# A change to a kernel

A Trainium2 kernel in raw Bass. Each change is traced through the code before it is run; then its result is given, and at the end why.

## The inputs

From the reference program:

~~~python
D_MODEL = 1024
BATCH = 1
SEQ = 256
DEPTH = 1
DEC_BATCH = 1
DEC_SEQ = 1024
PAST_LEN = 128
N_META = 16
D_MIX = D_MODEL
D_POOL = D_MIX // 4
POOL_WINDOWS = (2, 4, 8, 16)
N_POOL_GROUPS = len(POOL_WINDOWS)
D_POOL_GROUP = D_POOL // N_POOL_GROUPS
D_MLSTM = D_MIX - D_POOL
N_HEADS = 4
HEAD_DIM = D_MLSTM // N_HEADS
CHUNK = 64
CONV_K = 3
N_GATE = 4 * N_HEADS
N_IN = D_POOL + 4 * D_MLSTM + N_GATE
N_EXPERTS = 16
CAPACITY_FACTOR = 2
D_FF = D_MODEL
EPS = 1e-6
NEG = -1e30
kernel_name = "hybrid_pool_mlstm_ec_encoder"
_drawn_inputs = setup_inputs
def setup_inputs(seed: int = 0) -> dict:
    key = jax.random.key(seed)
    ks = jax.random.split(key, 20)
    f32 = jnp.float32
    nrm = lambda k, s, sc: jax.random.normal(k, s, f32) * sc
    gate_base = jnp.array([0.0, 0.0, 3.0, 3.0], f32)[None, :, None]
    return {
        "x_prompt": nrm(ks[0], (BATCH, SEQ, D_MODEL), 1.0),
        "x_sample": nrm(ks[1], (DEC_BATCH, DEC_SEQ, D_MODEL), 1.0),
        "meta_tokens": nrm(ks[2], (N_META, D_MODEL), 1.0),
        "norm1_g": 1.0 + nrm(ks[3], (DEPTH, D_MODEL), 0.02),
        "w_in": nrm(ks[4], (DEPTH, D_MODEL, N_IN), D_MODEL ** -0.5),
        "conv_w": nrm(ks[5], (DEPTH, CONV_K, 2 * D_MLSTM), CONV_K ** -0.5),
        "conv_b": nrm(ks[6], (DEPTH, 2 * D_MLSTM), 0.01),
        "gate_b": gate_base + nrm(ks[7], (DEPTH, 4, N_HEADS), 0.3),
        "pool_w": nrm(ks[8], (DEPTH, N_POOL_GROUPS, D_POOL_GROUP, D_POOL_GROUP), D_POOL_GROUP ** -0.5),
        "pool_scale": 1.0 + nrm(ks[9], (DEPTH, D_POOL), 0.02),
        "mh_norm_g": 1.0 + nrm(ks[10], (DEPTH, D_MLSTM), 0.02),
        "w_out": nrm(ks[11], (DEPTH, D_MIX, D_MODEL), D_MIX ** -0.5),
        "norm2_g": 1.0 + nrm(ks[12], (DEPTH, D_MODEL), 0.02),
        "w_router": nrm(ks[13], (DEPTH, D_MODEL, N_EXPERTS), D_MODEL ** -0.5),
        "w_gate": nrm(ks[14], (DEPTH, N_EXPERTS, D_MODEL, D_FF), D_MODEL ** -0.5),
        "w_up": nrm(ks[15], (DEPTH, N_EXPERTS, D_MODEL, D_FF), D_MODEL ** -0.5),
        "w_down": nrm(ks[16], (DEPTH, N_EXPERTS, D_FF, D_MODEL), D_FF ** -0.5),
        "final_g": 1.0 + nrm(ks[17], (D_MODEL,), 0.02),
    }
def setup_inputs(seed=0):
    import zlib
    import numpy as np
    out = dict(_drawn_inputs(seed))
    spreads = {}
    factors = {'norm1_g': 3.059,
     'conv_b': 37.131,
     'pool_scale': 4.212,
     'mh_norm_g': 11.78,
     'norm2_g': 3.659,
     'final_g': 8.214}
    for name, (base, spread) in spreads.items():
        noise = np.random.default_rng([zlib.crc32(name.encode()), seed]).standard_normal(out[name].shape)
        drawn = base * np.exp(spread * noise) if base else spread * noise
        out[name] = __import__('jax').numpy.asarray(drawn.astype(out[name].dtype))
    for name, factor in factors.items():
        out[name] = (out[name] * factor).astype(out[name].dtype)
    return out
~~~

## The kernel

This version passes the check below. Parts that the changes do not touch are left out, as marked.

~~~python
import math
import numpy as np
import concourse.bass as bass
from concourse import mybir
from concourse.alu_op_type import AluOpType as ALU
from contextlib import ExitStack
F32 = mybir.dt.float32
BF16 = mybir.dt.bfloat16
U32 = mybir.dt.uint32
ACT = mybir.ActivationFunctionType
AX = mybir.AxisListType
P = 128
D = 1024
KT = D // P
N_META = 16
SEQ_P, SEQ_S = 256, 1024
BOUND = N_META + SEQ_P
LEN = BOUND + N_META + SEQ_S
NT = -(-LEN // P)
# ... lines 20 to 25 stand in the diff
HD = 192
PAIR = 2 * HD
VW = HD + 1
NE = 16
Y_W = D_POOL + PAIR
CAP_P, CAP_S = 2 * 272 // NE, 2 * 1040 // NE
# ... lines 32 to 35 left out
LN_SCALE = math.log(HD ** -0.5)
ORDER_X = (1, 3, 0, 2) + tuple(range(4, NT))
ORDER_B = tuple(range(BT, NT)) + tuple(range(BT))
SPLIT = 7
STEP_A, STEP_B = SPLIT - BT, NT - BT
CHUNKS = ((0, 512), (512, 1024), (1024, LEN))
BW = 32
NR = BW + 4
def layout():
    o, at = {}, 0
    for name, n in (("hT", KT * T), ("qT", 3 * T), ("kT", 3 * 1424), ("og", NT * PAIR), ("v", NT * 2 * VW + 2),
                    ("Cb", NT * 3 * VW + 1), ("W", 2 * KT * PAIR), ("Z", 1424), ("negM", T), ("E", 512),
                    ("Pm", 512), ("inter", 4 * VW), ("num", 4 * VW), ("kw", 2 * PAIR), ("Cf", 3 * VW + 1),
                    ("hh", 2 * PAIR), ("mhg", PAIR), ("q1h", T + 16), ("pw", 2 * P), ("junk", HD)):
# ... lines 50 to 53 left out
def bank_plan():
# ... lines 55 to 60 left out
    for p in range(2):
# ... lines 62 to 67 left out
        else:
            keys += [("vo", p, i, 1) for i in range(NT)]
# ... lines 70 to 90 left out
    plan, used = {}, [0, 0, 0]
    for n, key in enumerate(keys):
        used[n % 3] += 1
        plan[key] = (n % 3, used[n % 3])
# ... lines 95 to 104 left out
def encoder_program(nc, x_prompt, x_sample, meta, g1, w_in, conv_w, conv_b, gate_b, pool_w, pool_scale,
                    mh_g, w_out, g2, w_router, w_gate, w_up, w_down, final_g, rcount, y_all):
    plan, off = bank_plan(), layout()
# ... lines 108 to 112 left out
    with ctx:
# ... lines 114 to 117 left out
        arena = sb("arena", [P, off["end"]])
        def area(name, n, parts=P, shift=0):
            a = off[name] + shift if isinstance(name, str) else name + shift
            return arena[0:parts, a:a + n]
# ... lines 122 to 131 left out
        ps = [ctx.enter_context(nc.psum_tensor(f"bank{b}", [P, 512], F32)) for b in range(8)]
        hT = area("hT", KT * T).rearrange("p (k t) -> p k t", k=KT)
# ... lines 134 to 137 left out
        og = area("og", NT * PAIR).rearrange("p (i h d) -> p i h d", i=NT, h=2)
# ... lines 139 to 141 left out
        RING_E = 5
        decay = [[area("W", 512, shift=((0, 3328)[p]) + s * 512).rearrange("p (q t) -> p q t", q=4) for s in range(RING_E)] for p in range(2)]
        Wb = [area("W", KT * PAIR, shift=s * KT * PAIR).rearrange("p (k n) -> p k n", k=KT) for s in range(2)]
        Z = area("Z", 1424)
# ... lines 146 to 153 left out
        OGW = PAIR + 16
        Wo = area("W", KT * OGW).rearrange("p (k n) -> p k n", k=KT)
# ... lines 156 to 163 left out
        own_gates = area("Z", NT * 2 * NR).rearrange("p (i r n) -> p i r n", i=NT, r=2)
# ... lines 165 to 175 left out
        wout = area(0, KT * D).rearrange("p (k n) -> p k n", k=KT)
        wout_in = sem("wout_in")
        junk_b = area(47 * D, D)
        full = [sem(f"bank{b}_full") for b in range(8)]
        free = [sem(f"bank{b}_free") for b in range(8)]
# ... lines 181 to 204 left out
        o0_full, o0_free, o0_open = sem("o0_full"), sem("o0_free"), sem("o0_open")
# ... lines 206 to 221 left out
        def multiplied(eng, key):
            b, k = plan[key]
            eng.wait_ge(full[b], k)
        def read_out(eng, key):
            b, k = plan[key]
            eng.wait_ge(free[b], k)
# ... lines 228 to 242 left out
        x_t = [area("W", D, shift=2 * Y_W + s * D) for s in range(2)]
        yT_t, x2, t_t, tT_t = ([slab(2 * n + s) for s in range(2)] for n in range(4))
# ... lines 245 to 281 left out
        PARTS = ((BT, SPLIT), (SPLIT, NT), (0, BT))
        AF_TILES = ((BT, BT + 4), (BT + 4, SPLIT), (SPLIT, NT), (0, BT))
        RANGES = ((REAL[1][0], SPLIT * P, 0), (SPLIT * P, LEN, RANK_S))
# ... lines 285 to 292 left out
        def load_x3(sp, n):
# ... lines 294 to 296 left out
            for p0, src in x_rows[i]:
                sp.dma_start(x_t[n % 2][p0:p0 + src.shape[0], :], src).then_inc(x3_in[n % 2], 16)
        def x3_count(n):
            return 16 * sum(len(x_rows[ORDER_B[a]]) for a in range(n % 2, n + 1, 2))
        with nc.Block() as block:
            @block.sync
            def _(sp):
                w_view = w_in[0].rearrange("(k p) n -> p k n", p=P)
                def load_w(n):
# ... lines 306 to 310 left out
                    to = (Wo[:, :, 0:w], Wu)[n] if n < 2 else Wb[n % 2][:, :, :]
                    sp.dma_start(to, w_view[:, :, c:c + w]).then_inc(w_slot_in[n % 2], 16)
# ... lines 313 to 317 left out
                def load_x(i):
                    if i == NT - 1:
                        sp.wait_ge(x_clear, 1)
                    for p0, src in x_rows[i]:
                        sp.dma_start(xin[i][p0:p0 + src.shape[0], :], src).then_inc(x_in[i], 16)
# ... lines 323 to 326 left out
                sp.dma_start(Wo[:, :, PAIR:OGW], w_view[:, :, 3328:3344]).then_inc(gw_in, 16)
# ... lines 328 to 344 left out
                sp.dma_start(mhg, mh_g[0:1, 0:PAIR].to_broadcast([P, PAIR])).then_inc(mhg_in, 16)
                load_w(2)
                for j in range(2):
# ... lines 348 to 351 left out
                    for g in range(2):
                        sp.dma_start(rc_t[64 * g:64 * g + 64, :], rcount[2 * j + g:2 * j + g + 1, :].to_broadcast([64, LEN + GAP])).then_inc(params_in, 16)
                for n in range(3, len(w_blocks)):
# ... lines 355 to 361 left out
                    if n == 3:
                        sp.wait_ge(rows_ready, 1)
                        for d in range(2):
                            sp.dma_start(neg_d[:, 2 - 2 * d:4 - 2 * d, :], negM[d * BW:d * BW + 4, :]).then_inc(rows_out_d, 16)
# ... lines 366 to 371 left out
                    if n == 6:
                        sp.wait_ge(og_ready, NT)
                        sp.dma_start(mhg, mh_g[0:1, PAIR:D_ML].to_broadcast([P, PAIR])).then_inc(mhg_in, 16)
                        sp.wait_ge(y_scaled, 1)
                        sp.dma_start(y_d[:, D_POOL:D_POOL + PAIR].rearrange("(i p) n -> p i n", p=P),
                                     area("og", NT * PAIR).rearrange("p (i n) -> p i n", i=NT)).then_inc(y_out, 16)
# ... lines 378 to 381 left out
                sp.dma_start(wout, w_out[0].rearrange("(k p) n -> p k n", p=P)).then_inc(wout_in, 16)
# ... lines 383 to 392 left out
            def _(pool):
# ... lines 394 to 419 left out
                for j in range(2):
# ... lines 421 to 431 left out
                    st.do(pool.tensor_tensor(mixed[j][:, BOUND:LEN], weighed[:, BOUND + GAP:], U[j][:, BOUND + 2 * GAP:UW - GAP], ALU.subtract))
                    st.settle()
                    pool.sem_inc(mixed_ready, 1)
                def mask_decay(p, i):
                    pool.wait_ge(decay_in[i % RING_E], 16 * (p * len(range(i % RING_E, NT, RING_E)) + i // RING_E + 1))
                    to = decay[p][i % RING_E].rearrange("p (d h) t -> p d h t", d=2)
                    pool.tensor_tensor(to, to, masks[:, 1 if i == BT else 0, :, :].unsqueeze(2).to_broadcast([P, 2, 2, P]),
                                       ALU.add).then_inc(decay_masked, 1)
                for p in range(2):
                    for i in range(NT):
                        if p:
                            read_out(pool, ("vo", p, i, 1))
# ... lines 444 to 446 left out
                        pool.tensor_tensor(og[:, i, :, :], og[:, i, :, :],
# ... lines 448 to 450 left out
                    for i in range(NT):
# ... lines 452 to 455 left out
                        pool.tensor_tensor(og[:, i, :, :], og[:, i, :, :], hh[:, i % 2, :, :], ALU.mult).then_inc(y_raw, 1)
# ... lines 457 to 460 left out
                    ogf = area("og", NT * PAIR).rearrange("p (n d) -> p n d", d=HD)
                    pool.tensor_tensor(ogf, ogf, ss_h[:, :].unsqueeze(2).to_broadcast([P, 2 * NT, HD]), ALU.mult).then_inc(y_scaled, 1)
            @block.scalar
            def _(act):
                st = Steps(act, act_step)
                def evac(key, out, src, func=ACT.Copy, **kw_):
# ... lines 467 to 472 stand in the diff
                    src = ps[6 + i % 2]
# ... lines 474 to 479 stand in the diff
                                              src[:, PAIR + 8 * r:PAIR + 8 * r + 8].rearrange("p (d n) -> p d n", d=2), ACT.Copy)
                    last.then_inc(o0_free, 1)
                act.wait_ge(eps_set, 1)
                st.do(act.activation(small[:, 93:94], small[:, 94:95], ACT.Sqrt))
                for i in range(NT):
                    tile = ORDER_X[i]
# ... lines 486 to 498 left out
                def apart(out, first, gap, b, lo, hi):
                    if lo < BOUND:
                        act.activation(out[:, first + lo:first + BOUND], ps[b][:, 0:BOUND - lo], ACT.Copy)
                    at = max(lo, BOUND)
                    return act.activation(out[:, first + gap + at:first + gap + hi], ps[b][:, at - lo:hi - lo], ACT.Copy)
# ... lines 504 to 509 left out
                for j in range(2):
                    for c, (lo, hi) in enumerate(CHUNKS):
                        b, k = plan[("u", j, c)]
                        act.wait_ge(full[b], k)
                        if j == 0 and c == 0:
                            act.wait_ge(zeroed, 3)
                        apart(U[j], GAP, GAP, b, lo, hi).then_inc(free[b], 1)
                def rows_out(out, src, func, **kw_):
                    st.do(act.activation(out[0:BW, :], src[0:BW, :], func, **kw_))
                    st.do(act.activation(out[BW:NR, :], src[BW:NR, ::-1], func, **kw_))
                def gate_rows_first():
                    act.wait_ge(rows_dve, 2)
                    for lo_p, hi_p, rev in ((0, BW, slice(None)), (BW, NR, slice(None, None, -1))):
# ... lines 523 to 533 left out
                def conv_centre(p, w, j):
# ... lines 535 to 539 left out
                    for c, (lo, hi) in enumerate(CHUNKS):
                        b, k = plan[("qk", p, w, j, c)]
                        act.wait_ge(full[b], k)
                        if n == 0 and c == 0:
                            act.wait_ge(zeroed, 4)
                        apart(Z, 1, 1, b, lo, hi).then_inc(free[b], 1)
                    act.wait_ge(free[b], k)
# ... lines 547 to 551 left out
                def silu(p, w, j):
# ... lines 553 to 560 left out
                    else:
                        act.activation(qkT[w][:, j, 0:LEN], qkT[w][:, j, 0:LEN], ACT.Silu).then_inc(silu_done, 1)
                def weigh_keys(key, p, i, d, n):
                    b, k = plan[key]
                    act.wait_ge(full[b], k)
                    if n >= 2:
                        multiplied(act, state_key[n - 2])
                    for h in range(2):
                        r = row(d, 2 * p + h)
                        last = act.activation(kw[:, n % 2, h, :], ps[b][:, h * HD:(h + 1) * HD], ACT.Copy, scale=cols[:, i, 1, r:r + 1])
                    last.then_inc(free[b], 1)
# ... lines 572 to 590 left out
                for p in range(2):
                    for w in range(2):
                        for j in range(3):
# ... lines 594 to 598 left out
                                    wd = min(512, T - lo)
                                    evac(("po", n // 3, n % 3), ypool[n // 3][:, lo:lo + wd], lambda b, wd=wd: b[:, 0:wd])
                            silu(p, w, j)
                            if (p, w, j) == (0, 0, 1):
                                for i in range(NT):
                                    evac(("rc", i), cols[:, i, :, :], lambda b: b[:, 0:4 * NR].rearrange("p (a n) -> p a n", a=4))
# ... lines 605 to 612 stand in the diff
                        act.activation(o_gate, o_gate, ACT.Sigmoid).then_inc(o0_open, 1)
                        read_out(act, ("sp",))
                    for i in range(NT):
# ... lines 616 to 621 stand in the diff
                        weigh_keys(("kb", p, i), p, i, 1, n)
                        n += 1
                    decays(p, 0, p * NT)
                    for i in range(NT):
                        if i + 1 < NT:
                            weigh_keys(("kf", p, i), p, i, 0, n)
                            n += 1
                        m = p * NT + i
                        if m:
                            act.wait_ge(free[7], m)
                        for half in range(2):
                            if i == EMPTY[half]:
                                continue
                            act.wait_ge(full[4 + half], carried(half, m) + 1)
                            for hd in range(2):
                                q = 2 * half + hd
                                r = row(ORDER[q][0], 2 * p + hd)
                                last = act.activation(inter[:, q, :], ps[4 + half][:, hd * VW:(hd + 1) * VW], ACT.Copy,
                                                      scale=cols[:, i, 0, r:r + 1])
                            last.then_inc(free[4 + half], 1)
# ... lines 642 to 644 left out
                            square_hh(p, i - 1)
                    square_hh(p, NT - 1)
                    act.wait_ge(ms_ready, p + 1)
                    act.activation(ss_h[:, :], ss_h[:, :], ACT.Sqrt).then_inc(rms_ready, 1)
            @block.vector
            def _(dve):
# ... lines 651 to 656 stand in the diff
                st.do(dve.memset(small[:, 95:96], LN_SCALE))
                def move_xT(i):
                    multiplied(dve, ("x", i, 1))
                    b = plan[("x", i, 1)][0]
                    dve.tensor_copy(hT[:, 4:8, tile_cols(ORDER_X[i])], ps[b][:, :].rearrange("p (k t) -> p k t", k=4)).then_inc(free[b], 1)
                def move_gates(i):
                    tile = ORDER_X[i]
                    b, k = plan[("gt", i)]
                    dve.wait_ge(full[b], k)
                    src = ps[b][0:NR, 0:2 * P].rearrange("p (r t) -> p r t", r=2)
                    st.do(dve.tensor_copy(R01[0:BW, :, tile_cols(tile)], src[0:BW, :, :]))
                    dve.tensor_copy(R01[BW:NR, :, tile_cols(NT - 1 - tile)], src[BW:NR, :, ::-1]).then_inc(free[b], 1)
                for i in range(NT):
# ... lines 670 to 676 left out
                    dve.scalar_tensor_tensor(xn[i % 2], xin[ORDER_X[i]], small[:, 48 + i:49 + i], g1b, ALU.mult, ALU.mult).then_inc(xn_done, 1)
# ... lines 678 to 699 left out
                st.do(dve.tensor_scalar(R[0], R[0], gb[:, 0:1], None, ALU.add))
                st.do(dve.tensor_scalar(R[1], R[1], gb[:, 1:2], None, ALU.add))
# ... lines 702 to 737 left out
                st.do(dve.tensor_tensor(tiles(R[6]), tiles(R[0]), R[4][:, P - 1:T:P].unsqueeze(2).to_broadcast([NR, NT, P]), ALU.subtract))
# ... lines 739 to 743 left out
                def outer_taps(p, w, j):
# ... lines 745 to 747 left out
                    for n_tap, c0 in ((0, ct), (2, 24 + ct)):
                        for n_seq, (lo, hi) in enumerate(REAL):
                            o = qkT[w][:, j, lo:hi]
                            st.do(dve.scalar_tensor_tensor(o, Z[:, lo + n_seq + n_tap:hi + n_seq + n_tap], par[:, c0:c0 + 1], o, ALU.mult, ALU.add))
                        st.settle()
                    dve.sem_inc(taps_done, 1)
                    if n in (0, 3):
                        st.do(dve.memset(qkT[w][:, :, LEN:T], 0.0))
                        st.settle()
                def update_state(new, old, k0, k1, p, d, i):
                    for j in range(3):
                        b, k = plan[k0 if j < 2 else k1]
                        if j != 1:
                            dve.wait_ge(full[b], k)
                        a = (p * 2 + d) * 3 + j
                        c = (j % 2) * VW
                        last = dve.scalar_tensor_tensor(new[:, j, :], old[:, j, :], spc[:, a, i:i + 1], ps[b][:, c:c + VW], ALU.mult, ALU.add)
                        if j == 0:
                            st.do(last)
                        else:
                            last.then_inc(free[b], 1)
                    dve.wait_ge(free[b], k)
                for p in range(2):
                    for w in range(2):
                        for j in range(3):
                            outer_taps(p, w, j)
                            if (p, w, j) == (0, 0, 0):
                                dve.wait_ge(mixed_ready, 2)
                                dve.memset(q1h[0:64, :], 0.0).then_inc(zeroed, 1)
# ... lines 777 to 782 stand in the diff
                        dve.wait_ge(free[b], k)
                    st.do(dve.memset(Cf[:, :, :], 0.0))
                    st.settle()
                    for i in range(NT - 1, 0, -1):
                        update_state(Cb[:, i - 1, :, :], Cb[:, i, :, :], ("cb0", p, i), ("cb1", p, i), p, 1, i)
                    for i in range(NT):
                        m = p * NT + i
                        dve.wait_ge(decay_taken, m + 1)
                        b, k = plan[("S", p, i)]
                        dve.wait_ge(full[b], k)
                        if m:
                            dve.wait_ge(full[7], m)
                        S = ps[b][:, 0:2 * P].rearrange("p (h t) -> p h t", h=2).unsqueeze(1).to_broadcast([P, 2, 2, P])
                        e4 = E.rearrange("p (d h t) -> p d h t", d=2, h=2)
                        dve.tensor_tensor(Pm.rearrange("p (d h t) -> p d h t", d=2, h=2), S, e4, ALU.mult).then_inc(free[b], 1)
                        if i + 1 < NT:
                            update_state(Cf, Cf, ("cf0", p, i), ("cf1", p, i), p, 0, i)
                        for half in range(2):
                            dve.wait_ge(full[6 + half], m + 1)
                            q = slice(2 * half, 2 * half + 2)
                            own = ps[6 + half][:, 0:2 * VW].rearrange("p (q d) -> p q d", q=2)
                            if i == EMPTY[half]:
                                dve.tensor_copy(num[:, q, :], own).then_inc(free[6 + half], 1)
                            else:
                                dve.wait_ge(free[4 + half], carried(half, m) + 1)
                                dve.tensor_tensor(num[:, q, :], own, inter[:, q, :], ALU.add).then_inc(free[6 + half], 1)
                        dve.wait_ge(free[7], m + 1)
                        den = num[:, :, HD]
# ... lines 811 to 821 left out
                        for h in range(2):
                            st.do(dve.tensor_scalar(hh[:, i % 2, h, :], num[:, h, 0:HD], small[:, 8 + h:9 + h], None, ALU.mult))
                        st.settle()
                        for h in range(2):
                            st.do(dve.scalar_tensor_tensor(hh[:, i % 2, h, :], num[:, 2 + h, 0:HD], small[:, 10 + h:11 + h],
                                                           hh[:, i % 2, h, :], ALU.mult, ALU.add))
# ... lines 828 to 830 left out
                    dve.tensor_scalar(ss_h[:, :], ss_h[:, :], 1.0 / HD, EPS, ALU.mult, ALU.add).then_inc(ms_ready, 1)
                    dve.wait_ge(rms_ready, p + 1)
                    dve.reciprocal(ss_h[:, :], ss_h[:, :]).then_inc(rs_ready, 1)
            @block.tensor
            def _(pe):
                def bank(key):
                    b, k = plan[key]
# ... lines 838 to 843 stand in the diff
                        read_out(pe, ("x", i, h))
                    if i == 0:
                        pe.wait_ge(w_slot_in[0], 16)
# ... lines 847 to 854 stand in the diff
                    b = bank(("gt", i))
                    for r in range(2):
                        last = pe.transpose(ps[b][0:NR, r * P:(r + 1) * P], gtok[:, ORDER_X[i], r * NR:(r + 1) * NR], ident[:, :])
                    last.then_inc(full[b], 1)
                pe.wait_ge(ident_done, 1)
                for i in range(NT):
                    pe.wait_ge(xn_done, i + 1)
                    for h in range(2):
# ... lines 863 to 866 left out
                        last.then_inc(full[b], 1)
# ... lines 868 to 876 left out
                pe.transpose(ps[b][:, 0:48], prow[0:48, :], ident[0:48, 0:48]).then_inc(full[b], 1)
                pe.wait_ge(w_slot_in[1], 16)
                for j in range(2):
                    for c, (lo, hi) in enumerate(CHUNKS):
                        b = bank(("u", j, c))
                        for k in range(KT):
                            last = pe.matmul(ps[b][:, 0:hi - lo], Wu[:, k, j * P:(j + 1) * P], hT[:, k, lo:hi], start=k == 0, stop=k == KT - 1)
                        last.then_inc(full[b], 1)
                def state_products(k0, k1, p, i, n, d):
# ... lines 886 to 890 left out
                    pe.matmul(ps[b0][0:64, VW:2 * VW], kwf[:, P:HD], v[:, i, 0, :], start=True, stop=True)
                    pe.matmul(ps[b0][64:P, VW:2 * VW], kwf[:, HD:2 * P], v[:, i, 1, :], start=True, stop=True).then_inc(full[b0], 1)
                    b1 = bank(k1)
                    pe.matmul(ps[b1][:, 0:VW], kwf[:, 2 * P:3 * P], v[:, i, 1, :], start=True, stop=True).then_inc(full[b1], 1)
# ... lines 895 to 897 left out
                def transpose_keys(key, i):
                    b = bank(key)
                    for j in range(3):
                        last = pe.transpose(ps[b][:, j * P:(j + 1) * P], kT[:, j, tile_cols(i)], ident[:, :])
                    last.then_inc(full[b], 1)
                def tokens_by_block(p, w, nb):
# ... lines 904 to 909 stand in the diff
                def gate_columns():
                    pe.wait_ge(rows_ready, 1)
                    for i in range(NT):
                        b = bank(("rc", i))
                        for n, rr in enumerate((R[1], R[2], R[3], R[5])):
                            last = pe.transpose(ps[b][:, n * NR:(n + 1) * NR], rr[:, tile_cols(i)], ident[0:NR, 0:NR])
                        last.then_inc(full[b], 1)
                    b = bank(("sp",))
                    for pp in range(2):
                        for d in range(2):
                            for j in range(3):
                                a = ((pp * 2 + d) * 3 + j) * NT
                                for h in ((0,), (0, 1), (1,))[j]:
                                    parts = slice(0, P) if j != 1 else slice(64 * h, 64 * h + 64)
                                    n = P if j != 1 else 64
                                    r = row(d, 2 * pp + h)
                                    last = pe.matmul(ps[b][parts, a:a + NT], ident[0:NR, r:r + 1].to_broadcast([NR, n]),
                                                     S1[:, :], start=True, stop=True)
                    last.then_inc(full[b], 1)
                pe.wait_ge(masks_done, 1)
                for p in range(2):
                    for w in range(2):
                        nb = 2 + 3 * p + w * (1 + p)
                        pe.wait_ge(w_slot_in[nb % 2], 16 * (nb // 2 + 1))
                        for j in range(3):
                            if (p, w, j) == (0, 0, 2):
                                gate_columns()
                            for c, (lo, hi) in enumerate(CHUNKS):
                                b = bank(("qk", p, w, j, c))
                                for k in range(KT):
                                    last = pe.matmul(ps[b][:, 0:hi - lo], Wb[nb % 2][:, k, j * P:(j + 1) * P], hT[:, k, lo:hi],
                                                     start=k == 0, stop=k == KT - 1)
                                last.then_inc(full[b], 1)
                        if w == 0 and p:
                            tokens_by_block(p, 1, 6)
                        if p == 0 and w == 0:
                            pe.wait_ge(pw_ready, 1)
                            for j in range(2):
                                pe.wait_ge(mixed_ready, j + 1)
                                src = mixed[j]
                                for g in range(3):
                                    b = bank(("po", j, g))
                                    for a in range(4 * g, min(4 * g + 4, NT)):
                                        c = (a - 4 * g) * P
                                        last = pe.matmul(ps[b][:, c:c + P], src[:, tile_cols(a)], pw[:, j, :], start=True, stop=True)
                                    last.then_inc(full[b], 1)
# ... lines 956 to 959 left out
                    pe.wait_ge(free[b], k)
# ... lines 961 to 966 left out
                    for i in range(NT):
# ... lines 968 to 973 left out
                        last.then_inc(full[b], 1)
                        if i + 1 < NT:
                            transpose_keys(("kf", p, i), i)
                        for half, d in ((0, 1), (1, 0)):
                            if i == EMPTY[half]:
                                continue
                            if carried(half, m):
                                pe.wait_ge(free[4 + half], carried(half, m))
# ... lines 982 to 987 left out
                            last.then_inc(full[4 + half], 1)
# ... lines 989 to 992 left out
                        for half in range(2):
                            if m:
                                pe.wait_ge(free[6 + half], m)
# ... lines 996 to 999 left out
                            last.then_inc(full[6 + half], 1)
        with nc.Block() as block:
            @block.sync
            def _(sp):
                def load_expert(s):
                    sp.dma_start(ring[s], expert_source(s, slice(0, 1))).then_inc(slot_in[s], 16)
                for n in range(NT):
# ... lines 1007 to 1016 left out
                    sp.dma_start(acc_d[i * P:(i + 1) * P, :], x2[n % 2]).then_inc(x2_out[n % 2], 16)
# ... lines 1018 to 1040 left out
            def _(act):
                st = Steps(act, sem("act_step_b"))
                def move(key, out, parts=P, w=512):
                    multiplied(act, key)
                    act.activation(out, ps[plan[key][0]][0:parts, 0:w], ACT.Copy).then_inc(free[plan[key][0]], 1)
# ... lines 1046 to 1048 left out
                def exponentials(part):
                    lo, hi = PARTS[part]
                    act.wait_ge(soft_dve, part + 1)
                    act.activation(L[:, lo:hi, :], L[:, lo:hi, :], ACT.Exp).then_inc(soft_act, 1)
                def affinities(g):
                    lo, hi = AF_TILES[g]
                    src = ps[plan[("af", g)][0]]
                    if g == 0:
                        act.wait_ge(af_blank, 1)
                        multiplied(act, ("af", g))
                        act.activation(AF_two[32:TWO, LATE + lo * P:LATE + BOUND], src[0:NE, 0:BOUND - lo * P], ACT.Copy)
                    if g < 3:
                        move(("af", g), AF[:, lo * P:hi * P], NE, (hi - lo) * P)
                        return
                    multiplied(act, ("af", g))
                    b = plan[("af", g)][0]
                    act.activation(AF_two[32:TWO, LATE:LATE + hi * P], src[0:NE, 0:hi * P], ACT.Copy).then_inc(free[b], 1)
                halves("yT", 0, yT_t)
                for n in range(NT + 1):
                    if n:
                        halves("tT", n - 1, tT_t)
                    if n + 1 < NT:
                        halves("yT", n + 1, yT_t)
                    if n:
                        move(("lg", n - 1), L[:, ORDER_B[n - 1], :], P, NE)
# ... lines 1074 to 1077 left out
                    if n < NT:
# ... lines 1079 to 1081 left out
                        st.do(act.activation(junk_b, x2[n % 2], ACT.Square, accum_out=small[:, n:n + 1]))
# ... lines 1083 to 1089 left out
                exponentials(2)
                affinities(3)
            @block.vector
            def _(dve):
                st = Steps(dve, topk_step)
                def add(n, h):
# ... lines 1096 to 1102 stand in the diff
                    dve.wait_ge(x2_sq, n + 1)
                    st.do(dve.reciprocal(small[:, 48 + n:49 + n], small[:, 32 + n:33 + n]))
                    if n == 0:
                        dve.wait_ge(g2_in, 16)
                    st.settle()
                    dve.scalar_tensor_tensor(t_t[n % 2], x2[n % 2], small[:, 48 + n:49 + n], g2b, ALU.mult, ALU.mult).then_inc(t_ready, 1)
                def softmax(part, n):
                    lo, hi = PARTS[part]
                    Lp, sm = L[:, lo:hi, :], smx[:, lo:hi]
                    wide = sm.unsqueeze(2).to_broadcast([P, hi - lo, NE])
# ... lines 1113 to 1117 left out
                    st.do(dve.tensor_reduce(sm, Lp, AX.X, ALU.add))
# ... lines 1119 to 1122 left out
                def rank(part, r0, r1, parts=NE):
                    lo, hi, at = RANGES[part]
                    for r in range(r0, r1):
                        c = slice(at + 8 * r, at + 8 * r + 8)
                        top, where, row_ = vals_two[0:parts, c], inds_two[0:parts, c], AF_two[0:parts, lo:hi]
# ... lines 1128 to 1170 left out
                st.do(dve.tensor_scalar(later, ib, float(RANGES[1][0]), None, ALU.add))
# ... lines 1172 to 1179 left out
                dve.tensor_tensor(rows, rows, later, ALU.add).then_inc(ranked_ready, 1)
                multiplied(dve, ("ix",))
                b = plan[("ix",)][0]
# ... lines 1183 to 1188 left out
            def _(pe):
                def bank(key):
                    b, k = plan[key]
                    if k > 1:
                        pe.wait_ge(free[b], k - 1)
                    return b
                def transposes(name, n, source):
                    for h in range(2):
# ... lines 1197 to 1199 left out
                        last.then_inc(full[b], 1)
                def transpose_y(n):
                    pe.wait_ge(y_in[n % 2], 16 * (n // 2 + 1))
                    pe.wait_ge(y_scaled_b, n + 1)
                    own = og[:, ORDER_B[n], :, :].rearrange("p h d -> p (h d)")
# ... lines 1205 to 1208 left out
                def logits(n):
                    if n == 0:
                        pe.wait_ge(wr_in, 16)
                    read_out(pe, ("tT", n, 1))
                    b = bank(("lg", n))
                    for k in range(KT):
                        last = pe.matmul(ps[b][:, 0:NE], tT_t[n % 2][:, k * P:(k + 1) * P], wr[:, k, :], start=k == 0, stop=k == KT - 1)
# ... lines 1216 to 1221 stand in the diff
                    last.then_inc(full[b], 1)
                def affinities(g):
                    b = bank(("af", g))
                    lo, hi = AF_TILES[g]
                    for i in range(lo, hi):
                        last = pe.transpose(ps[b][0:NE, (i - lo) * P:(i - lo + 1) * P], L[:, i, :], ident[:, :])
                    last.then_inc(full[b], 1)
# ... lines 1229 to 1253 left out
                for blk, (lo, hi) in enumerate(((0, P), (P, SLOTS))):
                    for w in range(2):
                        c = (2 * blk + w) * NE
                        last = pe.transpose(ps[b][0:hi - lo, c:c + NE], ranked[:, w, lo:hi], ident[0:NE, 0:NE])
                last.then_inc(full[b], 1)
        xeT = arena[:, 2048:2048 + KT * SLOTS].rearrange("p (k s) -> p k s", k=KT)
        hidT = arena[:, 3360:3360 + KT * SLOTS].rearrange("p (k s) -> p k s", k=KT)
        sil = arena[:, 4672:4672 + 4 * SLOTS].rearrange("p (b f s) -> p b f s", b=2, f=2)
        yeT = arena[:, 5328:5328 + KT * SLOTS].rearrange("p (k s) -> p k s", k=KT)
# ... lines 1263 to 1285 left out
        with nc.Block() as block:
# ... lines 1287 to 1303 left out
            def _(pool):
# ... lines 1305 to 1313 left out
                def scatter(e, n_steps):
# ... lines 1315 to 1321 left out
                    for blk, n in BLKS:
                        pool.indirect_dma_start(out=acc_d[:, :], out_offset=bass.IndirectOffsetOnAxis(ap=cur_scatter[0:n, blk, :], axis=0),
                                                in_=yeS[0:n, blk, :], in_offset=None, compute_op=ALU.add).then_inc(acc_out, 16)
# ... lines 1325 to 1350 left out
            def _(act):
# ... lines 1352 to 1358 left out
                def results_pair(e, dp):
                    act.wait_ge(dn_full, e * 4 + dp + 1)
                    act.activation(yeT[:, 2 * dp:2 * dp + 2, :], pair_of_tiles(4 + dp % 2), ACT.Copy).then_inc(dn_done, 1)
# ... lines 1362 to 1460 left out
            def _(pe):
                def transpose_rows(e, m, first=False):
                    if not first:
                        pe.wait_ge(t_done, e * 4 + m)
                    to = gathered(None if first else e, m)
# ... lines 1466 to 1544 left out
        for lo, hi in REAL:
# ... lines 1546 to 1562 left out
~~~

## The check

Each version is built for the chip and then run in the instruction-level simulator with its race detector on. The run must end, and the outputs must be finite and agree with the reference within bounds. A version can fail by a data race, a semaphore race, a deadlock, NaN or inf, wrong values, a read of memory that it has not written, or a refusal by the build. The simulator fills memory that was never written with NaN and refuses most reads of bytes that still belong to an earlier tile.

## Change 1, to the kernel above

~~~diff
--- before.py
+++ after.py
@@ -20,6 +20,8 @@
 T = NT * P
 BT = BOUND // P
 REAL = ((0, BOUND), (BOUND, LEN))
+TAIL = LEN - (NT - 1) * P
+QUARTERS = P // TAIL
 GAP = 8
 ZW, UW = LEN + 3, LEN + 3 * GAP
 D_POOL, D_ML = 256, 768
@@ -467,6 +469,14 @@
                     b, k = plan[key]
                     act.wait_ge(full[b], k)
                     return act.activation(out, src(ps[b]), func, **kw_).then_inc(free[b], 1)
+                def tail_out(key, out, func):
+                    b, k = plan[key]
+                    act.wait_ge(full[b], k)
+                    w = PAIR // QUARTERS
+                    for g in range(QUARTERS):
+                        c = g * w % HD
+                        last = act.activation(out[0:TAIL, NT - 1, g * w // HD, c:c + w], ps[b][g * TAIL:(g + 1) * TAIL, 0:w], func)
+                    last.then_inc(free[b], 1)
                 def move_xT(i):
                     evac(("x", i, 0), hT[:, 0:4, tile_cols(ORDER_X[i])], lambda b: b[:, :].rearrange("p (k t) -> p k t", k=4))
                 def take_o(i):
@@ -474,6 +484,16 @@
                     act.wait_ge(o0_full, i + 1)
                     if i == 0:
                         act.wait_ge(zeroed, 1)
+                    if ORDER_X[i] == NT - 1:
+                        w = OGW // QUARTERS
+                        for g in range(QUARTERS):
+                            hi = min(w, PAIR - g * w)
+                            act.activation(area("og", hi, TAIL, (NT - 1) * PAIR + g * w), src[g * TAIL:(g + 1) * TAIL, 0:hi], ACT.Copy)
+                        for r in range(2):
+                            last = act.activation(own_gates[0:TAIL, ORDER_X[i], r, :].rearrange("p (d n) -> p d n", n=4)[:, 0:NR // 4:BW // 4, :],
+                                                  src[P - TAIL:P, hi + 8 * r:hi + 8 * r + 8].rearrange("p (d n) -> p d n", d=2), ACT.Copy)
+                        last.then_inc(o0_free, 1)
+                        return
                     act.activation(og[:, ORDER_X[i], :, :], src[:, 0:PAIR].rearrange("p (h d) -> p h d", h=2), ACT.Copy)
                     for r in range(2):
                         last = act.activation(own_gates[:, ORDER_X[i], r, :].rearrange("p (d n) -> p d n", n=4)[:, 0:NR // 4:BW // 4, :],
@@ -605,8 +625,9 @@
                                 evac(("sp",), spc[:, :, :], lambda b: b[:, 0:12 * NT].rearrange("p (a n) -> p a n", a=12))
                         if w == 0 and p:
                             act.wait_ge(y_out, 16)
-                            for i in range(NT):
+                            for i in range(NT - 1):
                                 evac(("vo", p, i, 1), og[:, i, :, :], lambda b: b[:, 0:PAIR].rearrange("p (h d) -> p h d", h=2), ACT.Sigmoid)
+                            tail_out(("vo", p, NT - 1, 1), og, ACT.Sigmoid)
                     if p == 0:
                         act.wait_ge(o0_free, NT)
                         o_gate = area("og", NT * PAIR)
@@ -616,6 +637,9 @@
                         b, k = plan[("vo", p, i, 0)]
                         if i == 0:
                             act.wait_ge(ones_set, 1)
+                        if i == NT - 1:
+                            tail_out(("vo", p, i, 0), v, ACT.Copy)
+                            continue
                         evac(("vo", p, i, 0), v[:, i, :, 0:HD], lambda b: b[:, 0:PAIR].rearrange("p (h d) -> p h d", h=2))
                     n = p * (2 * NT - 2)
                     for i in range(NT - 1, 0, -1):
@@ -651,6 +675,8 @@
                 st = Steps(dve, dve_step)
                 dve.memset(xin[NT - 1], 0.0).then_inc(x_clear, 1)
                 dve.memset(small[:, 94:95], EPS).then_inc(eps_set, 1)
+                for lo, hi in ((TAIL, 2 * TAIL), (2 * TAIL, P)):
+                    dve.memset(og[lo:hi, NT - 1, :, :], 0.0)
                 dve.memset(gtok, 0.0).then_inc(zeroed, 1)
                 dve.memset(gb[:, :], 0.0).then_inc(zeroed, 1)
                 dve.memset(pw[:, :, :], 0.0).then_inc(pw_zeroed, 1)
@@ -777,6 +803,8 @@
                     if p == 0:
                         b, k = plan[("rc", NT - 1)]
                         dve.wait_ge(full[b], k)
+                        for lo, hi in ((TAIL, 2 * TAIL), (2 * TAIL, P)):
+                            dve.memset(v[lo:hi, NT - 1, :, 0:HD], 0.0)
                         dve.memset(v[:, :, :, HD:VW], 1.0).then_inc(ones_set, 1)
                         st.do(dve.memset(Cb[:, NT - 1, :, :], 0.0))
                         b, k = plan[("sp",)]
@@ -838,6 +866,12 @@
                     if k > 1:
                         pe.wait_ge(free[b], k - 1)
                     return b
+                def tail_block(to, tokens, weights, w):
+                    for k in range(KT):
+                        for g in range(QUARTERS):
+                            last = pe.matmul(to[g * TAIL:(g + 1) * TAIL, 0:w], tokens(k), weights(k)[:, g * w:(g + 1) * w],
+                                             start=k == 0, stop=k == KT - 1)
+                    return last
                 def output_gate(i):
                     src = tile_cols(ORDER_X[i])
                     for h in range(2):
@@ -847,8 +881,11 @@
                         pe.wait_ge(gw_in, 16)
                     if i > 1:
                         pe.wait_ge(o0_free, i - 1)
-                    for k in range(KT):
-                        last = pe.matmul(ps[6 + i % 2][:, 0:OGW], hT[:, k, src], Wo[:, k, :], start=k == 0, stop=k == KT - 1)
+                    if ORDER_X[i] == NT - 1:
+                        last = tail_block(ps[6 + i % 2], lambda k: hT[:, k, LEN - TAIL:LEN], lambda k: Wo[:, k, :], OGW // QUARTERS)
+                    else:
+                        for k in range(KT):
+                            last = pe.matmul(ps[6 + i % 2][:, 0:OGW], hT[:, k, src], Wo[:, k, :], start=k == 0, stop=k == KT - 1)
                     last.then_inc(o0_full, 1)
                 def gate_rows(i):
                     pe.wait_ge(o0_free, i + 1)
@@ -904,6 +941,10 @@
                     pe.wait_ge(w_slot_in[nb % 2], 16 * (nb // 2 + 1))
                     for i in range(NT):
                         b = bank(("vo", p, i, w))
+                        if i == NT - 1:
+                            tail_block(ps[b], lambda k: hT[:, k, LEN - TAIL:LEN], lambda k: Wb[nb % 2][:, k, :],
+                                       PAIR // QUARTERS).then_inc(full[b], 1)
+                            continue
                         for k in range(KT):
                             last = pe.matmul(ps[b][:, 0:PAIR], hT[:, k, tile_cols(i)], Wb[nb % 2][:, k, :], start=k == 0, stop=k == KT - 1)
                         last.then_inc(full[b], 1)
@@ -1096,7 +1137,14 @@
                     multiplied(dve, ("wo", n, h))
                     b = plan[("wo", n, h)][0]
                     c = slice(512 * h, 512 * h + 512)
-                    dve.tensor_tensor(x2[n % 2][:, c], ps[b][:, :], x_t[n % 2][:, c], ALU.add).then_inc(free[b], 1)
+                    if ORDER_B[n] == NT - 1:
+                        w = 512 // QUARTERS
+                        for g in range(QUARTERS):
+                            c = slice(512 * h + g * w, 512 * h + (g + 1) * w)
+                            last = dve.tensor_tensor(x2[n % 2][0:TAIL, c], ps[b][g * TAIL:(g + 1) * TAIL, 0:w], x_t[n % 2][0:TAIL, c], ALU.add)
+                        last.then_inc(free[b], 1)
+                    else:
+                        dve.tensor_tensor(x2[n % 2][:, c], ps[b][:, :], x_t[n % 2][:, c], ALU.add).then_inc(free[b], 1)
                     read_out(dve, ("wo", n, h))
                     dve.sem_inc(x2_ready, 1)
                 def norm(n):
@@ -1216,6 +1264,14 @@
                     last.then_inc(full[b], 1)
                 def project(n, h):
                     b = bank(("wo", n, h))
+                    if ORDER_B[n] == NT - 1:
+                        w = 512 // QUARTERS
+                        for k in range(KT):
+                            for g in range(QUARTERS):
+                                last = pe.matmul(ps[b][g * TAIL:(g + 1) * TAIL, 0:w], yT_t[n % 2][:, k * P:k * P + TAIL],
+                                                 wout[:, k, 512 * h + g * w:512 * h + (g + 1) * w], start=k == 0, stop=k == KT - 1)
+                        last.then_inc(full[b], 1)
+                        return
                     for k in range(KT):
                         last = pe.matmul(ps[b][:, :], yT_t[n % 2][:, k * P:(k + 1) * P], wout[:, k, 512 * h:512 * h + 512],
                                          start=k == 0, stop=k == KT - 1)
~~~

### Trace

1. The diff, hunk by hunk.
   - Constants: `TAIL`, `QUARTERS`.
   - ACT `tail_out`: reads a planned bank, writes tile NT-1 of `og` or `v`, one `free[b]` increment.
   - ACT `take_o`: tail branch from bank 6 or 7 into `og` and `own_gates`, one `o0_free`.
   - ACT "vo" loops: the last tile goes through `tail_out`.
   - DVE: two early memsets of `og[32.., NT-1]`; later two memsets of `v[32.., NT-1, :, 0:HD]`.
   - PE `tail_block`, used by `output_gate` and `tokens_by_block`.
   - Second block: DVE `add` and PE `project` split the last tile's 512 columns over four partition groups.

2. Numbers. BOUND = 272, LEN = 272 + 16 + 1024 = 1312, NT = 11, T = 1408, BT = 2. TAIL = 1312 − 1280 = 32 and QUARTERS = 4. The last tile has 32 real tokens. Group g uses PSUM partitions 32g to 32g+31, so starts are 0, 32, 64, 96. Widths: `OGW // QUARTERS` = 100, `PAIR // QUARTERS` = 96, `512 // QUARTERS` = 128. All divide exactly.

3. `tail_block` writes `to[g * TAIL:(g + 1) * TAIL, 0:w]` with stationary `hT[:, k, 1280:1312]` (K=128, M=32) and moving `weights(k)[:, g*w:(g+1)*w]`. Result: partition 32g+t, column c holds token 1280+t, weight column g·w+c. The four accumulations are open at once in one bank: at k=0 all four use `start`, at k=1 all accumulate. Does the start of g=1 clear g=0's bits? The Trainium skill's PSUM page gives the cleared region as the bank times the 32-partition quadrants written. Each group has M=32 in its own quadrant, so g=0's bits survive and k=1 adds.

4. Is an output starting at partition 96 legal? The TensorE page gives 0/32/64/96 as tile positions, with the output's start partition as the column tile. K starts at row 0 with 128 rows, so all four are column tiles of one row position, and the PSUM page's collision between different row tiles does not arise. Output widths of 100, 96 and 128 fp32 stay within one bank.

5. `output_gate(i)`: `ORDER_X[10]` = 10, so the branch is taken at i=10 on bank 6. The wait is `o0_free >= 9`, meaning takes 0 to 8 are finished; take 8 was bank 6's last reader. One `o0_full` increment follows from the last matmul; MATMULs complete in program order, so it covers all 32. `gate_rows(10)` waits `o0_free >= 11`, which the tail branch still supplies once.

6. `take_o` tail: g=0,1,2 copy 100 columns, g=3 copies min(100, 384−300) = 84, landing at og columns 0, 100, 200, 300 of tile 10 in partitions 0..31: total 384. After the loop `hi` = 84, and gates are weight columns 384..399, which is group 3 local 84..99. `src[P - TAIL:P, hi + 8 * r:hi + 8 * r + 8]` reads partitions 96..127, columns 84..91 and 92..99. Correct. ACT reads one quadrant and writes another, 32 partitions each; nothing in the page on operand partitions forbids a shift of start partition.

7. What are the gate rows 32..127 of tile 10 now? `own_gates` is an 11 × 2 × 36 view at "Z". PE transposes `gtok[:, ORDER_X[i], r * NR:(r + 1) * NR]`, and `take_o` waits `zeroed` >= 1, the increment of `dve.memset(gtok, 0.0)`. The definition of `gtok` is left out; index shape and wait fit it being the same bytes. Then the pad rows are 0, just what the old matmul on zeroed pad tokens gave.

8. `og` pad rows: DVE memsets 32..63 and 64..127 of tile 10. Start 32 with 32 rows and start 64 with 64 rows cover exactly what ACT no longer writes. The first reader is the whole-area Sigmoid on `o_gate`. Is it ordered after an increment-less memset? The next DVE instruction, `memset(gtok)`, increments `zeroed`, and ACT waits on it; VectorE is strict FIFO. A second chain runs through `xn_done`, PE and `o0_full`.

   Does the early memset hit something else living in og tile 10, for instance an `xin` slot? The placement of `xin` is left out. Other og tiles are written from i=0 while inputs are still in flight, which fits og not being input staging, but tile 10 itself was previously written only at i=10. This stays an unseen line, not a finding.

9. og for p=1: `tail_out` writes rows 0..31 with Sigmoid; rows 32..127 retain the p=0 product. With zero q/k pads (`memset(qkT[w][:, :, LEN:T], 0.0)`) the pad outputs `num` should be zero, so the stale product is finite, essentially zero. It is multiplied again, and those rows are tokens beyond LEN. Rewriting is ordered: ACT waits `y_out` 16 before the loop, and Pool waits `read_out(pool, ("vo", p, i, 1))`, still fed by one `free[b]`.

10. `tail_out` indices: w=96, g=0..3 gives head g·96//192 = 0,0,1,1 and c = 0,96,0,96. Writing `out[0:32, 10, head, c:c+96]` fits both og (192 wide) and v (193 wide, ones column untouched). Only the last of four ACTIVATEs increments `free[b]`; ACT is strict FIFO, so the earlier three are done by then. `k` counts keep one increment per key.

11. `v` pads: at p=0 DVE zeroes rows 32..127, columns 0..191 of both heads, before the ones memset that increments `ones_set`. ACT waits `ones_set` at i=0, then its tail `free[b]` passes the order on to PE. Could the zeroing strike live bytes in v? The ones memset has the same preceding wait on ("rc", NT-1) and already touches tile 10 at columns 192 and 385; the old ACT copy overwrote the remaining bytes just afterwards. For p=1 nothing re-zeroes, but the ones also persist from p=0, so v is not reused between. Without this memset the state products would read rows that ACT no longer writes; with it they read zeros.

12. `tokens_by_block` tail: `.then_inc(full[b], 1)` on the returned last matmul, then `continue`: one increment as before. At p=1 w=1 and at w=0 the ACT consumer for i=10 is `tail_out` in each case, so producer and consumer layouts pair.

13. `project`: ORDER_B puts tile 10 at n=8. `yT_t[0][:, k*128:k*128+32]` selects the 32 real tokens; weights `512h + 128g`. `add` at n=8 reads `ps[b][32g:32g+32, 0:128]` and writes `x2[0][0:32, 512h+128g ..]`. Each has one PSUM input and one SBUF input at partition 0, so the two-SBUF-input quadrant rule does not apply. The final instruction increments, then `read_out` waits before `x2_ready`.

14. x2 rows 32..127 at n=8 keep tile n=6's values from the same slot. Are they written, and do they matter? n=6 wrote all 128 rows, finite. Square, norm, logits and the `acc_d` store treat them as tokens 1312..1407. `RANGES` stops ranking at LEN, and final outputs stop at LEN too. The softmax is along experts per token. So the stale rows cannot enter an output. `load_x3` likewise fills only the real rows of `x_t`.

15. Weighing. Layouts, bit clearing, increments and pad zeros all close. The riskiest new access is the use of pad rows of `v` and `og` no longer written by evacuation; `dve.memset(v[lo:hi, NT-1, :, 0:HD], 0.0)` ahead of `ones_set`, and the og memsets ahead of `zeroed`, close it. Residual doubts are the unseen aliasing of og tile 10 and builder rules on partition 96. The forecast is a pass.

Verdict before the run: it passes the check (chance of passing: 80 in 100).

### Result

The version passed the check. It also gave the right result on a Trainium2 chip.

## Why change 1 passed

A near version read memory that it had not written, or went out of bounds:

~~~text
RuntimeError: Attempt to read data for sbuf tensor arena (id: 6) accessed memory that's partially uninitialized
~~~

From that version to this one:

~~~diff
--- before.py
+++ after.py
@@ -676,4 +676,6 @@
                 dve.memset(xin[NT - 1], 0.0).then_inc(x_clear, 1)
                 dve.memset(small[:, 94:95], EPS).then_inc(eps_set, 1)
+                for lo, hi in ((TAIL, 2 * TAIL), (2 * TAIL, P)):
+                    dve.memset(og[lo:hi, NT - 1, :, :], 0.0)
                 dve.memset(gtok, 0.0).then_inc(zeroed, 1)
                 dve.memset(gb[:, :], 0.0).then_inc(zeroed, 1)
~~~

The place most easily broken is the set of `og` rows that evacuation no longer writes. In `take_o`, the tail branch copies only into partitions 0 to 31 of tile NT-1 (`area("og", hi, TAIL, (NT - 1) * PAIR + g * w)`), because the 32 real tokens now occupy 32 PSUM partitions per column quarter. Before the change, one copy wrote all 128 rows.

The readers did not shrink: `act.activation(o_gate, o_gate, ACT.Sigmoid)` covers `area("og", NT * PAIR)` on every partition. Rows 32 to 127 of tile 10 therefore need another writer, and the two memsets of `og[lo:hi, NT - 1, :, :]` supply it, over rows 32 to 63 and 64 to 127. They precede `dve.memset(gtok, 0.0).then_inc(zeroed, 1)` on VectorE's FIFO queue, and `take_o` waits on `zeroed` before its first copy.

The near version lacks exactly these memsets. Its message reports a read of `arena` that is partially uninitialized; the message names no instruction, so the whole-area Sigmoid is the likely reader. The deciding rule is the checker's: most reads of memory never written are refused. `v` has the same gap, closed by the memset ahead of `ones_set`.

The four open accumulations are safe by the skill's PSUM page: `first_mm` clears only the quadrants written, and each group owns one.

The trace in hindsight. The forecast was right. Step 8 decided it: it found the rows ACT stopped writing, the memsets that cover them, the first reader `o_gate` and the order through `zeroed`. Step 11 did the same for `v`, and step 3 closed the bit clearing by quadrant.



Step 7 rested on a left-out definition of `gtok`, and step 8 left the aliasing of og tile 10 open; the pass shows that neither does harm in the simulator, and the correct chip result agrees, but the left-out definitions stay unseen. Step 9's "essentially zero" is an inference through left-out lines; no run isolates it. The doubt about output starts at partition 96 is settled by the build and the chip run.

To carry over. When a change narrows a write to the real rows of a padded tile, list every later read that still spans the full tile and find, for each, an ordered write of the remaining rows.
